# A change to a kernel

A Trainium2 kernel in Tile for eight cores. Each change is traced through the code before it is run; then its result is given, and at the end why.

## The inputs

From the reference program:

~~~python
D_MODEL = 2048
BATCH = 1
SEQ = 256
DEPTH = 1
N_MIXERS = 3
N_HEADS = 16
HEAD_DIM = D_MODEL // N_HEADS
D_FF = 4 * D_MODEL
CONV_WIDTH = 31
MOBA_BLOCK = 256
MOBA_TOPK = 3
MOBA_Q_CHUNK = 16
FOX_Q_BLOCK = 128
NORM_EPS = 1e-6
NEG_INF = -1e30
LAYER_MIXERS = tuple(i % N_MIXERS for i in range(DEPTH))
N_CONV = LAYER_MIXERS.count(0)
N_MOBA = LAYER_MIXERS.count(1)
N_FOX = LAYER_MIXERS.count(2)
kernel_name = 'hybrid_conv_moba_fox_decoder'
_drawn_inputs = setup_float32
def setup_float32(seed: int = 0) -> dict:
    key = jax.random.key(0)
    ks = iter(jax.random.split(key, 32))
    d = D_MODEL
    sd = d ** -0.5
    return {
        'x': _normal(next(ks), (BATCH, SEQ, d), 1.0),
        'c': _normal(next(ks), (BATCH, d), 1.0),
        'norm1_g': 1.0 + _normal(next(ks), (DEPTH, d), 0.02),
        'norm2_g': 1.0 + _normal(next(ks), (DEPTH, d), 0.02),
        'mod_w': _normal(next(ks), (DEPTH, d, 6 * d), 0.5 * sd),
        'mod_b': _normal(next(ks), (DEPTH, 6 * d), 0.02),
        'mlp_w1': _normal(next(ks), (DEPTH, d, D_FF), sd),
        'mlp_w2': _normal(next(ks), (DEPTH, D_FF, d), D_FF ** -0.5),
        'conv_w_in': _normal(next(ks), (N_CONV, d, 2 * d), sd),
        'conv_b_in': _normal(next(ks), (N_CONV, 2 * d), 0.02),
        'conv_dw_w': _normal(next(ks), (N_CONV, CONV_WIDTH, d), CONV_WIDTH ** -0.5),
        'conv_dw_b': _normal(next(ks), (N_CONV, d), 0.02),
        'conv_ln_g': 1.0 + _normal(next(ks), (N_CONV, d), 0.02),
        'conv_ln_b': _normal(next(ks), (N_CONV, d), 0.02),
        'conv_w_out': _normal(next(ks), (N_CONV, d, d), sd),
        'conv_b_out': _normal(next(ks), (N_CONV, d), 0.02),
        'moba_w_qkv': _normal(next(ks), (N_MOBA, d, 3 * d), sd),
        'moba_q_g': 1.0 + _normal(next(ks), (N_MOBA, HEAD_DIM), 0.02),
        'moba_k_g': 1.0 + _normal(next(ks), (N_MOBA, HEAD_DIM), 0.02),
        'moba_w_o': _normal(next(ks), (N_MOBA, d, d), sd),
        'fox_w_in': _normal(next(ks), (N_FOX, d, 4 * d + N_HEADS), sd),
        'fox_b_f': 2.0 + _normal(next(ks), (N_FOX, N_HEADS), 0.5),
        'fox_q_g': 1.0 + _normal(next(ks), (N_FOX, HEAD_DIM), 0.02),
        'fox_k_g': 1.0 + _normal(next(ks), (N_FOX, HEAD_DIM), 0.02),
        'fox_w_o': _normal(next(ks), (N_FOX, d, d), sd),
    }
def setup_float32(seed=0):
    import zlib
    import numpy as np
    out = dict(_drawn_inputs(seed))
    spreads = {}
    factors = {'norm1_g': 4.607,
     'norm2_g': 3.335,
     'conv_b_in': 4.783,
     'conv_ln_g': 4.246,
     'conv_ln_b': 4.767,
     'conv_b_out': 2.942,
     'conv_dw_b': 7.004}
    for name, (base, spread) in spreads.items():
        noise = np.random.default_rng([zlib.crc32(name.encode()), seed]).standard_normal(out[name].shape)
        drawn = base * np.exp(spread * noise) if base else spread * noise
        out[name] = jnp.asarray(drawn.astype(out[name].dtype))
    for name, factor in factors.items():
        out[name] = (out[name] * factor).astype(out[name].dtype)
    return out
def setup_inputs():
    return {k: jnp.asarray(v).astype(jnp.bfloat16) for k, v in setup_float32(0).items()}
~~~

## The kernel

This version passes the check below.

~~~python
from concourse import mybir
import concourse.bass as bass
from concourse.masks import make_identity
BF = mybir.dt.bfloat16
F32 = mybir.dt.float32
AF = mybir.ActivationFunctionType
OP = mybir.AluOpType
AX = mybir.AxisListType
GROUPS = [list(range(8))]
ALL = ("core_a", "core_b", "hbm")
TAPS = 31
EPS = 1e-6
R_DW, R_BIN, R_MODB, R_N1, R_N2, R_DWB, R_LNG, R_LNB, R_BOUT, NROWS = 0, 31, 33, 39, 40, 41, 42, 43, 44, 45
def input_shard_spec():
    return {
        "x": (None, None, ALL),
        "norm1_g": (None, ALL),
        "norm2_g": (None, ALL),
        "conv_dw_w": (None, None, ALL),
        "conv_dw_b": (None, ALL),
        "conv_ln_g": (None, ALL),
        "conv_ln_b": (None, ALL),
        "conv_b_out": (None, ALL),
        "conv_w_out": (None, None, ALL),
        "mlp_w1": (None, None, ALL),
        "mlp_w2": (None, ALL, None),
    }
def sync_dep(tc, frm, to, reason):
    tc.add_manual_dep(
        frm.ins, to.ins.name,
        mybir.DependencyInfo(mybir.DependencyClass.Sync, mybir.DependencyReason.DATA),
        reason=reason,
    )
def kernel(tc, ins, outs):
    ET = mybir.EngineType
    with (
        tc.sbuf_pool(name="wts", bufs=1) as wp,
        tc.sbuf_pool(name="act", bufs=1) as ap,
        tc.sbuf_pool(name="tmp", bufs=2) as tp,
        tc.psum_pool(name="acc", bufs=6) as accp,
        tc.psum_pool(name="misc", bufs=2) as mp,
        tc.manual_schedule(engines={ET.PE, ET.Activation, ET.DVE, ET.Pool, ET.SP}),
    ):
        build(tc, ins, outs[0], wp, ap, tp, accp, mp)
def build(tc, ins, out, wp, ap, tp, accp, mp):
    nc = tc.nc
    V, A, T, P, S = nc.vector, nc.scalar, nc.tensor, nc.gpsimd, nc.sync
    if True:
        def acc(name):
            return accp.tile([128, 512], F32, tag="acc", name=name)
        def misc(name, dt=F32, cols=512):
            return mp.tile([128, cols], dt, tag="misc", name=name)
        def small(name, n=2):
            return ap.tile([128, n], F32, name=name)
        x_own = ap.tile([128, 2, 256], BF, name="x_own")
        c_row = ap.tile([16, 128], BF, name="c_row")
        crow = ap.tile([33, 256], BF, name="crow")
        crow1 = ap.tile([7, 256], BF, name="crow1")
        crow2 = ap.tile([5, 256], BF, name="crow2")
        A.dma_start(out=x_own[:], in_=ins["x"][0].rearrange("(b p) d -> p b d", p=128))
        A.dma_start(out=c_row[:], in_=ins["c"][0].rearrange("(k p) -> k p", p=128))
        pid = S.partition_id()
        dummy = small("dummy", 1)
        V.memset(dummy[:], 0.0)
        A.activation(dummy[:], dummy[:], AF.Silu)
        ident = ap.tile([128, 128], BF, name="ident")
        make_identity(nc, ident[:])
        zero16 = ap.tile([128, 256], BF, name="zero16")
        V.memset(zero16[:], 0.0)
        cpad = ap.tile([128, 16, 32], BF, name="cpad")
        V.memset(cpad[:], 0.0)
        ones_c = ap.tile([128, 1], BF, name="ones_c")
        V.memset(ones_c[:], 1.0 / 2048)
        ones16 = ap.tile([128, 256], BF, name="ones16")
        V.memset(ones16[:], 1.0)
        one16 = ap.tile([128, 1], BF, name="one16")
        V.memset(one16[:], 1.0)
        u_pad = ap.tile([128, 2, 288], BF, name="u_pad")
        V.memset(u_pad[:], 0.0)
        hs = ap.tile([128, 2, 258], BF, name="hs")
        V.memset(hs[:, :, 257:258], 0.0)
        shpad = ap.tile([128, 16, 32], BF, name="shpad")
        V.memset(shpad[:], 0.0)
        identf = ap.tile([128, 128], F32, name="identf")
        V.tensor_copy(identf[:], ident[:])
        id32 = ap.tile([128, 32], BF, name="id32")
        with nc.allow_low_precision("a 0/1 pattern"):
            V.tensor_reduce(id32[:], ident[:].rearrange("p (j c) -> p c j", j=4), AX.X, OP.add)
        sel = ap.tile([128, 4, 32], BF, name="sel")
        V.tensor_copy(sel[:], ident[:].rearrange("p (g c) -> p g c", g=4))
        modSC = wp.tile([128, 16, 256], BF, tag="ma", name="modSC")
        modSH = wp.tile([128, 16, 256], BF, tag="mb", name="modSH")
        w_in = wp.tile([128, 16, 2, 256], BF, tag="w16", name="w_in")
        w_out = wp.tile([128, 16, 256], BF, name="w_out")
        modG1 = wp.tile([128, 16, 256], BF, name="modG1")
        w1 = wp.tile([128, 16, 1024], BF, name="w1")
        mw = ins["mod_w"][0].rearrange("(k p) n -> p k n", p=128)
        loads = []
        LIMIT = 3 * 512 * 1024
        def load(dst, src, gate=None):
            d = S.dma_start(out=dst, in_=src)
            n = 2
            for e in dst.shape:
                n *= e
            tot = n
            for dd, m in reversed(loads):
                tot += m
                if tot > LIMIT:
                    sync_dep(tc, d, dd, "throttle")
                    break
            if gate is not None:
                sync_dep(tc, d, gate, "exchange first")
            loads.append((d, n))
            return d
        def load_mod(dst, chunk, gate=None):
            for q in range(2):
                load(dst[:, 8 * q:8 * q + 8, :], mw[:, 8 * q:8 * q + 8, bass.ds(pid * 256 + 2048 * chunk, 256)],
                     gate if q == 0 else None)
        wi = ins["conv_w_in"][0].rearrange("(k p) (h n) -> p k h n", p=128, h=2)
        def load_win(k0, k1, gate=None):
            for h in range(2):
                load(w_in[:, k0:k1, h, :], wi[:, k0:k1, h, bass.ds(pid * 256, 256)], gate)
                gate = None
        wo = ins["conv_w_out"][0].rearrange("(k p) n -> p k n", p=128)
        w1r = ins["mlp_w1"][0].rearrange("(k p) n -> p k n", p=128)
        w1v = w1r.rearrange("p (r i) n -> p i r n", i=2)
        w1t = w1.rearrange("p (r i) n -> p i r n", i=2)
        w2r = ins["mlp_w2"][0].rearrange("(k p) n -> p k n", p=128)
        load_mod(modSC, 1)
        S.dma_start(out=crow1[0:6, :],
                    in_=ins["mod_b"][0].rearrange("(j d) -> j d", j=6)[:, bass.ds(pid * 256, 256)])
        S.dma_start(out=crow1[6:7, :], in_=ins["norm1_g"][:, :])
        load_win(0, 2)
        S.dma_start(out=crow[R_DW:R_DW + 31, :], in_=ins["conv_dw_w"][0])
        S.dma_start(out=crow[R_BIN:R_BIN + 2, :],
                    in_=ins["conv_b_in"][0].rearrange("(j d) -> j d", j=2)[:, bass.ds(pid * 256, 256)])
        ex = ap.tile([128, 4096], BF, name="ex")
        xT_all = ex.rearrange("p (r j t) -> p r j t", r=8, j=2)
        v_all = ex.rearrange("p (j r t) -> p j r t", r=8, j=2)
        o_all = ex.rearrange("p (q r t) -> p q r t", r=8, q=2)
        sx_all = ap.tile([128, 8, 2], F32, name="sx_all")
        m_all = ap.tile([128, 8, 2], F32, name="m_all")
        sh_all = ap.tile([128, 8, 2], F32, name="sh_all")
        ln_all = ap.tile([128, 8, 4], F32, name="ln_all")
        h_all = ap.tile([128, 2, 8, 258], BF, name="h_all")
        s2_all = ap.tile([128, 8, 2], F32, name="s2_all")
        recv = ap.tile([128, 2, 8, 256], BF, name="recv")
        with tc.collective(
            replica_groups=GROUPS, sems=20,
            shared_outs=[ex[:], sx_all[:], m_all[:], sh_all[:], ln_all[:], h_all[:], s2_all[:], recv[:]],
        ) as cc:
            sems = list(cc.sems)
            def gather(dst, src, pattern="R p f -> S p R f"):
                sem = sems.pop(0)
                n = cc.remote_dma_broadcast_einops(dst, src, remote_sem=sem, repeat=pattern)
                cc.wait_inc(sem, n, acquire=[dst])
            def warm(n, pool=misc):
                ps = pool("warm")
                for _ in range(n):
                    T.matmul(ps[:, 0:256], lhsT=ident[:], rhs=zero16[:], start=True, stop=True)
            def mv_part(ps, w, n, lhs, ks):
                for k in ks:
                    g = k % 4
                    T.matmul(ps[32 * g:32 * g + 32, 0:n], lhsT=lhs[:, k, :], rhs=w[:, k, 0:n],
                             start=(k < 4), stop=(k >= 12), tile_position=(0, 32 * g))
            rows_op = [None]
            def mv_rows(ps, n, name):
                rows = tp.tile([128, 256], BF, tag="mrows3", name="mr_" + name, bufs=3)
                rows_op[0] = A.copy(rows[:, 0:n], ps[:, 0:n])
                return rows
            def mv_cols(rows, n, name, pool=misc):
                cp = pool("mc_" + name)
                for b in range(n // 128):
                    T.matmul(cp[:, b:b + 1], lhsT=rows[:, 128 * b:128 * b + 128], rhs=one16[:], start=True, stop=True)
                return cp
            def row_bcast(ps, col0, col):
                T.transpose(ps[:, col0:col0 + 128], col.to_broadcast([128, 128]), identf[:])
            def rstd_cols(dst, mean_sq, name):
                t = small("rt_" + name)
                V.tensor_scalar(t[:], mean_sq, EPS, None, OP.add)
                A.activation(t[:], t[:], AF.Sqrt)
                V.reciprocal(dst, t[:])
            warm(8)
            sx = small("sx")
            junk = ap.tile([128, 256], F32, name="junk")
            for b in range(2):
                A.activation(junk[:], x_own[:, b, :], AF.Square, scale=2048 ** -0.5, accum_out=sx[:, b:b + 1])
            gather(sx_all[:], sx[:])
            xT = ap.tile([128, 2, 256], BF, name="xT")
            xps = misc("xps", BF, 1024)
            for j in range(2):
                for b in range(2):
                    T.transpose(xps[:, 256 * j + 128 * b:256 * j + 128 * b + 128],
                                x_own[:, b, 128 * j:128 * j + 128], ident[:])
            cps = misc("cps", BF, 1024)
            T.transpose(cps[:, 0:16], c_row[:], ident[0:16, 0:16])
            A.activation(cpad[:, :, 0], cps[:, 0:16], AF.Silu)
            A.activation(dummy[:], dummy[:], AF.Sqrt)
            V.tensor_copy(xT[:], xps[:, 0:512].rearrange("p (j t) -> p j t", j=2))
            gather(xT_all[:].rearrange("p r j t -> p r (j t)"), xT[:].rearrange("p j t -> p (j t)"))
            ccol = ap.tile([128, 2, NROWS], F32, name="ccol")
            def con(row, j=None):
                return ccol[:, :, row] if j is None else ccol[:, j, row:row + 1]
            def const_cols(rows, n, r0, name):
                kps = misc("kps_" + name, BF, 1024)
                for j in range(2):
                    T.transpose(kps[:, 64 * j:64 * j + n], rows[:, 128 * j:128 * j + 128], ident[0:n, 0:n])
                V.tensor_copy(ccol[:, :, r0:r0 + n], kps[:, 0:128].rearrange("p (j n) -> p j n", j=2)[:, :, 0:n])
            warm(6)
            ps = misc("mv_sc1")
            mv_part(ps, modSC, 256, cpad, range(8))
            warm(4)
            const_cols(crow1, 7, R_MODB, "1")
            mv_part(ps, modSC, 256, cpad, range(8, 16))
            m1 = small("m1")
            V.tensor_scalar(m1[:], con(R_MODB + 1), 1.0, None, OP.add)
            sc1r = mv_rows(ps, 256, "sc1")
            sxt = small("sxt")
            V.tensor_reduce(sxt[:], sx_all[:].rearrange("p r b -> p b r"), AX.X, OP.add)
            r1 = small("r1")
            rstd_cols(r1[:], sxt[:], "x")
            A.activation(dummy[:], dummy[:], AF.Sigmoid)
            mA = mv_cols(sc1r, 256, "sc1")
            rps = misc("rps")
            for b in range(2):
                row_bcast(rps, 128 * b, r1[:, b:b + 1])
            mcol = small("mcol")
            ma_op = V.tensor_tensor(mcol[:], mA[:, 0:2], m1[:], OP.add)
            V.tensor_tensor(mcol[:], mcol[:], con(R_N1), OP.mult)
            gather(m_all[:], mcol[:])
            rstd1 = ap.tile([128, 256], F32, name="rstd1")
            V.tensor_copy(rstd1[:], rps[:, 0:256])
            load_win(2, 5, ma_op)
            load_win(5, 8)
            load_win(8, 10)
            load_mod(modSH, 0)
            load_win(10, 12)
            load_win(12, 14)
            load_win(14, 16)
            for r, n in ((R_N2, "norm2_g"), (R_DWB, "conv_dw_b"),
                         (R_LNG, "conv_ln_g"), (R_LNB, "conv_ln_b"), (R_BOUT, "conv_b_out")):
                S.dma_start(out=crow2[r - 40:r - 39, :], in_=ins[n][:, :])
            warm(8)
            xg = ap.tile([128, 8, 2, 256], BF, name="xg")
            for r in range(8):
                for j in range(2):
                    V.scalar_tensor_tensor(xg[:, r, j, :], xT_all[:, r, j, :], m_all[:, r, j:j + 1], rstd1[:],
                                           OP.mult, OP.mult)
            u_ps = {}
            for j in range(2):
                for h in range(2):
                    u_ps[h, j] = acc(f"u{h}{j}")
            def s1(j, h, k):
                T.matmul(u_ps[h, j][:, 0:256], lhsT=w_in[:, k, h, 128 * j:128 * j + 128],
                         rhs=xg[:, k // 2, k % 2, :], start=(k == 0), stop=False)
            def s1_k(ks):
                for k in ks:
                    for j in range(2):
                        for h in range(2):
                            s1(j, h, k)
            s1_k(range(5))
            const_cols(crow, 33, R_DW, "0")
            diag = ap.tile([128, 2, 32, 32], BF, name="diag")
            P.memset(diag[:, :, TAPS, :], 0.0)
            for j in range(2):
                P.tensor_tensor(diag[:, j, 0:TAPS], id32[:].unsqueeze(1).to_broadcast([128, TAPS, 32]),
                                ccol[:, j, R_DW:R_DW + TAPS].unsqueeze(2).to_broadcast([128, TAPS, 32]), OP.mult)
            s1_k(range(5, 10))
            ps = misc("mv_sh1")
            mv_part(ps, modSH, 256, cpad, range(16))
            sh1r = mv_rows(ps, 256, "sh1")
            sh_rows = rows_op[0]
            mS = mv_cols(sh1r, 256, "sh1")
            shcol = small("shcol")
            sh_op = V.tensor_tensor(shcol[:], mS[:, 0:2], con(R_MODB + 0), OP.add)
            gather(sh_all[:], shcol[:])
            V.tensor_copy(shpad[:, :, 0], sh_all[:].rearrange("p r j -> p (r j)"))
            s1_k(range(10, 14))
            const_cols(crow2, 5, R_N2, "2")
            win_f = w_in[:].rearrange("p k h n -> p k (h n)")
            bps = misc("bps")
            mv_part(bps, win_f, 512, shpad, range(16))
            brow = tp.tile([128, 512], BF, tag="mrows", name="mr_b")
            A.copy(brow[:], bps[:])
            for j in range(2):
                for h in (1, 0):
                    for k in range(14, 16):
                        s1(j, h, k)
            for j in range(2):
                for h in (1, 0):
                    T.matmul(u_ps[h, j][:, 0:256], lhsT=brow[:, 256 * h + 128 * j:256 * h + 128 * j + 128],
                             rhs=ones16[:], start=False, stop=True)
            for q in range(2):
                load(w_out[:, 8 * q:8 * q + 8, :], wo[:, 8 * q:8 * q + 8, :], sh_rows if q == 0 else None)
            load_mod(modG1, 2)
            modB = [wp.tile([128, 16, 256], BF, tag=("ma", "mb")[q], name=f"modB{q}") for q in range(2)]
            load_mod(modB[0], 4)
            def load_w1(i, r0, r1, gate=None):
                return load(w1t[:, i, r0:r1, :], w1v[:, i, r0:r1, :], gate)
            sg = [ap.tile([128, 256], F32, name=f"sg{j}") for j in range(2)]
            for j in range(2):
                A.activation(sg[j][:], u_ps[1, j][:, 0:256], AF.Sigmoid, bias=con(R_BIN + 1, j))
            A.activation(dummy[:], dummy[:], AF.Sqrt)
            pts = []
            for j in range(2):
                V.scalar_tensor_tensor(u_pad[:, j, 30:286], u_ps[0, j][:, 0:256], con(R_BIN, j), sg[j][:],
                                       OP.add, OP.mult)
                cps = [(misc if j == 1 and i > 1 else acc)(f"cp{j}{i}") for i in range(4)]
                for s in range(8):
                    for i in range(4):
                        T.matmul(cps[i][:, 0:259], lhsT=diag[32 * i:32 * i + 32, j, 4 * s:4 * s + 4, :],
                                 rhs=u_pad[32 * i:32 * i + 32, j, 4 * s:4 * s + 259],
                                 start=(s == 0), stop=(s == 7), tile_position=(32 * i, 0))
                pt = ap.tile([128, 4, 260], BF, name=f"pt{j}")
                pts.append((pt, cps))
            vf = ap.tile([128, 2, 256], F32, name="vf")
            v16 = ap.tile([128, 2, 256], BF, name="v16")
            q16 = ap.tile([128, 2, 256], BF, name="q16")
            st_ps = acc("st_ps")
            def evac_conv(j):
                pt, cps = pts[j]
                for i in range(4):
                    (A.copy if i % 2 == 0 else V.tensor_copy)(pt[:, i, 0:259], cps[i][:, 0:259])
            def combine(j):
                pt = pts[j][0]
                cv = [acc(f"cv{j}{b}") for b in range(2)]
                for b in range(2):
                    for g in range(4):
                        for i in range(4):
                            T.matmul(cv[b][32 * i:32 * i + 32, 0:128], lhsT=sel[:, g, :],
                                     rhs=pt[:, i, g + 128 * b:g + 128 * b + 128],
                                     start=(g == 0), stop=(g == 3), tile_position=(0, 32 * i))
                return cv
            def squares(j, cv):
                for b in range(2):
                    V.tensor_scalar(v16[:, j, 128 * b:128 * b + 128], cv[b][:, 0:128], con(R_DWB, j), None, OP.add)
                    c = 1 - b
                    q_op = A.activation(q16[:, j, 128 * c:128 * c + 128], cv[c][:, 0:128], AF.Square,
                                        bias=con(R_DWB, j))
                return q_op
            def stats(j):
                for s, b in ((0, 0), (1, 1), (0, 1), (1, 0)):
                    src, cidx = (v16, q16)[s], 2 * s + b
                    T.matmul(st_ps[:, cidx:cidx + 1], lhsT=src[:, j, 128 * b:128 * b + 128], rhs=ones_c[:],
                             start=(j == 0 and cidx == 0), stop=(j == 1), skip_group_check=True)
            evac_conv(0)
            evac_conv(1)
            cv0 = combine(0)
            squares(0, cv0)
            cv1 = combine(1)
            stats(0)
            q_op = squares(1, cv1)
            stats(1)
            st = small("st", 4)
            st_op = V.tensor_copy(st[:], st_ps[:, 0:4])
            gather(ln_all[:], st[:])
            for j, cv in enumerate((cv0, cv1)):
                for b in range(2):
                    A.activation(vf[:, j, 128 * b:128 * b + 128], cv[b][:, 0:128], AF.Identity, bias=con(R_DWB, j))
            load_mod(modB[1], 3, q_op)
            mvp = []
            def mod_mm(w, n):
                ps = acc("mv_" + n)
                mv_part(ps, w, 256, cpad, range(16))
                mvp.append((ps, n))
            mod_mm(modG1, "g1")
            warm(2, acc)
            lt = small("lt", 4)
            V.tensor_reduce(lt[:], ln_all[:].rearrange("p r b -> p b r"), AX.X, OP.add)
            mu2 = small("mu2")
            V.tensor_tensor(mu2[:], lt[:, 0:2], lt[:, 0:2], OP.mult)
            var = small("var")
            V.tensor_tensor(var[:], lt[:, 2:4], mu2[:], OP.subtract)
            V.tensor_scalar(var[:], var[:], 0.0, EPS, OP.max, OP.add)
            sd = small("sd")
            A.activation(sd[:], var[:], AF.Sqrt)
            A.activation(dummy[:], dummy[:], AF.Silu)
            lps = misc("lps")
            for b in range(2):
                row_bcast(lps, 128 * b, lt[:, b:b + 1])
            warm(3, acc)
            z = [ap.tile([128, 256], F32, name=f"z{j}") for j in range(2)]
            rl = small("rl")
            V.reciprocal(rl[:], sd[:])
            lps2 = misc("lps2")
            for b in range(2):
                row_bcast(lps2, 128 * b, rl[:, b:b + 1])
            mod_mm(modB[0], "sc2")
            warm(6, acc)
            mod_mm(modB[1], "sh2")
            for j in range(2):
                V.tensor_tensor(z[j][:], vf[:, j, :], lps[:, 0:256], OP.subtract)
            vT = ap.tile([128, 2, 256], BF, name="vT")
            for j in range(2):
                V.scalar_tensor_tensor(z[j][:], z[j][:], con(R_LNG, j), lps2[:, 0:256], OP.mult, OP.mult)
                v_op = A.activation(vT[:, j, :], z[j][:], AF.Silu, bias=con(R_LNB, j))
                if j == 0:
                    gate = v_op
                gather(v_all[:, j], vT[:, j, :])
            load_w1(0, 0, 3, gate)
            rows = [mv_rows(ps, 256, n) for ps, n in mvp]
            mcs = [mv_cols(r, 256, n, acc) for r, (ps, n) in zip(rows[:2], mvp)]
            g1p = small("g1p")
            V.scalar_tensor_tensor(g1p[:], mcs[0][:, 0:2], 1.0, con(R_MODB + 2), OP.add, OP.add)
            gb = small("gb")
            V.tensor_tensor(gb[:], g1p[:], con(R_BOUT), OP.mult)
            sc2 = small("sc2")
            V.tensor_tensor(sc2[:], mcs[1][:, 0:2], con(R_MODB + 4), OP.add)
            gs2 = small("gs2")
            V.scalar_tensor_tensor(gs2[:], sc2[:], 1.0, con(R_N2), OP.add, OP.mult)
            gg = small("gg")
            V.tensor_tensor(gg[:], g1p[:], gs2[:], OP.mult)
            xb = ap.tile([128, 2, 256], F32, name="xb")
            xbg = ap.tile([128, 2, 256], F32, name="xbg")
            for i in range(2):
                V.tensor_scalar(xb[:, i, :], xT[:, i, :], gb[:, i:i + 1], None, OP.add)
                V.tensor_scalar(xbg[:, i, :], xT[:, i, :], gb[:, i:i + 1], gs2[:, i:i + 1], OP.add, OP.mult)
            y_ps = [acc(f"y{i}") for i in range(2)]
            def wout_mm(i, j, r):
                return T.matmul(y_ps[i][:, 0:256], lhsT=w_out[:, 2 * r + j, 128 * i:128 * i + 128], rhs=v_all[:, j, r, :],
                         start=(j == 0 and r == 0), stop=(j == 1 and r == 7))
            for i in range(2):
                for j in range(2):
                    for r in range(8):
                        y_op = wout_mm(i, j, r)
                    if i == 0 and j == 0:
                        mS2 = mv_cols(rows[2], 256, "sh2")
                        V.tensor_tensor(hs[:, :, 256], mS2[:, 0:2], con(R_MODB + 3), OP.add)
                if i == 0:
                    gate = y_op
            x1T = ap.tile([128, 2, 256], F32, name="x1T")
            s2_ps = misc("s2_ps")
            for i in range(2):
                h_op = V.scalar_tensor_tensor(hs[:, i, 0:256], y_ps[i][:, 0:256], gg[:, i:i + 1], xbg[:, i, :],
                                              OP.mult, OP.add)
                gather(h_all[:, i], hs[:, i, :])
            load_w1(0, 3, 5, gate)
            load_w1(0, 5, 8)
            for q in range(4):
                load_w1(1, 2 * q, 2 * q + 2)
            w2t = [wp.tile([128, 4, 2048], BF, tag=("w16", "w2b")[q], name=f"w2_{q}") for q in range(2)]
            modG2 = wp.tile([128, 16, 256], BF, tag="ma", name="modG2")
            for f in range(8):
                load(w2t[f // 4][:, f % 4, :], w2r[:, f, :])
            load_mod(modG2, 5)
            u2 = ap.tile([128, 8, 256], BF, name="u2")
            def w1_mm(ps, f, i, r, start, stop):
                T.matmul(ps[:, 0:257], lhsT=w1[:, 2 * r + i, 128 * f:128 * f + 128], rhs=h_all[:, i, r, 0:257],
                         start=start, stop=stop)
            rstd2 = ap.tile([128, 256], F32, name="rstd2")
            def w1_post(ps, f):
                b = tp.tile([128, 1], F32, tag="b1", name="b1")
                z = tp.tile([128, 256], F32, tag="z1", name="z1")
                V.tensor_copy(b[:], ps[:, 256:257])
                V.tensor_tensor(z[:], ps[:, 0:256], rstd2[:], OP.mult)
                V.tensor_scalar(z[:], z[:], b[:], 0.0, OP.add, OP.max)
                A.activation(u2[:, f, :], z[:], AF.Square)
            f_ps = [acc(f"f{f}") for f in range(6)]
            def w1_even(rs):
                for r in rs:
                    for f in range(6):
                        w1_mm(f_ps[f], f, 0, r, r == 0, False)
            w1_even(range(3))
            for i in range(2):
                V.scalar_tensor_tensor(x1T[:, i, :], y_ps[i][:, 0:256], g1p[:, i:i + 1], xb[:, i, :], OP.mult, OP.add)
                sq = tp.tile([128, 256], BF, tag="sq", name="sq")
                A.activation(sq[:], x1T[:, i, :], AF.Square)
                for b in range(2):
                    T.matmul(s2_ps[:, 2 * i + b:2 * i + b + 1], lhsT=sq[:, 128 * b:128 * b + 128], rhs=ones_c[:],
                             start=True, stop=True)
            s2 = small("s2")
            V.tensor_copy(s2[:], s2_ps[:, 0:2])
            V.tensor_tensor(s2[:], s2[:], s2_ps[:, 2:4], OP.add)
            gather(s2_all[:], s2[:])
            w1_even(range(3, 6))
            x1t = ap.tile([128, 2, 256], F32, name="x1t")
            for b in range(2):
                xp = misc("xp")
                for i in range(2):
                    T.transpose(xp[:, 128 * i:128 * i + 128], x1T[:, i, 128 * b:128 * b + 128], identf[:])
                V.tensor_copy(x1t[:, b, :], xp[:, 0:256])
            w1_even(range(6, 8))
            for r in range(6):
                for f in range(6):
                    w1_mm(f_ps[f], f, 1, r, False, False)
            s2t = small("s2t")
            V.tensor_reduce(s2t[:], s2_all[:].rearrange("p r b -> p b r"), AX.X, OP.add)
            r2 = small("r2")
            rstd_cols(r2[:], s2t[:], "2")
            r2ps = misc("r2ps")
            for b in range(2):
                row_bcast(r2ps, 128 * b, r2[:, b:b + 1])
            V.tensor_copy(rstd2[:], r2ps[:, 0:256])
            for f in range(6):
                for r in (6, 7):
                    w1_mm(f_ps[f], f, 1, r, False, r == 7)
                w1_post(f_ps[f], f)
            for f in range(6, 8):
                ps = acc(f"f{f}")
                for i in range(2):
                    for r in range(8):
                        w1_mm(ps, f, i, r, i == 0 and r == 0, i == 1 and r == 7)
                w1_post(ps, f)
            part = ap.tile([128, 2, 8, 256], BF, name="part")
            w2v = [w[:].rearrange("p k (s c) -> p k s c", s=8) for w in w2t]
            def w2_mm(ps, f, b, s0, ns, c0, nc_):
                T.matmul(ps if isinstance(ps, bass.AP) else ps[:], lhsT=u2[:, f, 128 * b:128 * b + 128],
                         rhs=w2v[f // 4][:, f % 4, s0:s0 + ns, c0:c0 + nc_], start=(f == 0), stop=(f == 7))
            def evac(n, dst, ps):
                (A.copy if n % 2 == 0 else V.tensor_copy)(dst, ps)
            def send_piece(b, c0, n):
                sem = sems.pop(0)
                rv, pt_ = recv[:, b, :, c0:c0 + n], part[:, b, :, c0:c0 + n]
                inc = cc.remote_dma_broadcast_einops(rv, pt_, remote_sem=sem, rearrange="R p S f -> S p R f")
                cc.wait_inc(sem, inc, acquire=[rv])
            def finish_piece(b, c0, n, total=None):
                if total is None:
                    sp = acc("sum")
                    for r in range(8):
                        T.matmul(sp[:, 0:n], lhsT=ident[:], rhs=recv[:, b, r, c0:c0 + n],
                                 start=(r == 0), stop=(r == 7))
                    total = sp[:, 0:n]
                ft = tp.tile([128, 256], F32, tag="ft", name="ft")
                V.tensor_tensor(ft[:, 0:n], total, g2b[:, c0:c0 + n], OP.mult)
                fo = tp.tile([128, 256], BF, tag="fo", name="fo", bufs=4)
                op = V.tensor_tensor(fo[:, 0:n], ft[:, 0:n], x1t[:, b, c0:c0 + n], OP.add)
                gather(o_all[:, b, :, c0:c0 + n], fo[:, 0:n])
                return op
            def store(b, r0=0, r1=8):
                r = slice(r0, r1)
                return S.dma_start(out=out[0, 128 * b:128 * b + 128, :].rearrange("p (r c) -> p r c", r=8)[:, r],
                                   in_=o_all[:, b, r])
            def evac_piece(ps, c0, n):
                for g in range(2):
                    evac(g if c0 == 192 else 0, part[:, 1, 4 * g:4 * g + 4, c0:c0 + n],
                         ps[g][:, 0:4 * n].rearrange("p (s c) -> p s c", s=4))
                send_piece(1, c0, n)
            ps0 = [acc(f"o0{g}") for g in range(4)]
            for f in range(8):
                for g in range(4):
                    w2_mm(ps0[g], f, 0, 2 * g, 2, 0, 256)
            for g in range(4):
                evac(g, part[:, 0, 2 * g:2 * g + 2, :].rearrange("p s c -> p (s c)"), ps0[g][:])
            send_piece(0, 0, 256)
            def b1_mm(ps, g, c0, n, fs=range(8)):
                for f in fs:
                    w2_mm(ps[g][:, 0:4 * n], f, 1, 4 * g, 4, c0, n)
            ps = [acc(f"o1a{g}") for g in range(2)]
            b1_mm(ps, 0, 0, 128, range(5))
            gps = misc("mv_g2")
            mv_part(gps, modG2, 256, cpad, range(16))
            g2r = mv_rows(gps, 256, "g2")
            b1_mm(ps, 0, 0, 128, range(5, 8))
            mG2 = mv_cols(g2r, 256, "g2")
            g2p = small("g2p")
            V.scalar_tensor_tensor(g2p[:], mG2[:, 0:2], 1.0, con(R_MODB + 5), OP.add, OP.add)
            b1_mm(ps, 1, 0, 128, range(4))
            g2ps = misc("g2ps")
            for i in range(2):
                row_bcast(g2ps, 128 * i, g2p[:, i:i + 1])
            sums = [ap.tile([128, 256], F32, name=f"sum{e}") for e in range(2)]
            for e, eng, r0, r1 in ((0, P, 0, 3), (1, V, 3, 8)):
                eng.tensor_tensor(sums[e][:], recv[:, 0, r0, :], recv[:, 0, r0 + 1, :], OP.add)
                for r in range(r0 + 2, r1):
                    eng.tensor_tensor(sums[e][:], sums[e][:], recv[:, 0, r, :], OP.add)
            g2b = ap.tile([128, 256], F32, name="g2b")
            V.tensor_copy(g2b[:], g2ps[:, 0:256])
            V.tensor_tensor(sums[1][:], sums[0][:], sums[1][:], OP.add)
            b1_mm(ps, 1, 0, 128, range(4, 8))
            evac_piece(ps, 0, 128)
            finish_piece(0, 0, 256, sums[1][:])
            store(0, 0, 4)
            for c0 in (128, 192):
                ps = [acc(f"o1_{c0}_{g}") for g in range(2)]
                for g in range(2):
                    b1_mm(ps, g, c0, 64)
                evac_piece(ps, c0, 64)
            finish_piece(1, 0, 128)
            b_op = finish_piece(1, 128, 64)
            warm(8)
            finish_piece(1, 192, 64)
            sync_dep(tc, store(0, 4, 8), b_op, "exchanges first")
            store(1)
~~~

## The check

Each version is built for the chip and then run in the instruction-level simulator with its race detector on. The run must end, and the outputs must be finite and agree with the reference within bounds. A version can fail by a data race, a semaphore race, a deadlock, NaN or inf, wrong values, a read of memory that it has not written, or a refusal by the build. The simulator fills memory that was never written with NaN and refuses most reads of bytes that still belong to an earlier tile. Tile gives a tile its slot at its first write; tiles of one tag take their slots in the order in which the code first writes them, while other ready work may be reordered; a deadlock over slots is found when the kernel is built.

## Change 1, to the kernel above

~~~diff
--- before.py
+++ after.py
@@ -96,8 +96,7 @@
         w1 = wp.tile([128, 16, 1024], BF, name="w1")
         mw = ins["mod_w"][0].rearrange("(k p) n -> p k n", p=128)
         loads = []
-        LIMIT = 3 * 512 * 1024
-        def load(dst, src, gate=None):
+        def load(dst, src, gate=None, limit=1536):
             d = S.dma_start(out=dst, in_=src)
             n = 2
             for e in dst.shape:
@@ -105,7 +104,7 @@
             tot = n
             for dd, m in reversed(loads):
                 tot += m
-                if tot > LIMIT:
+                if tot > limit * 1024:
                     sync_dep(tc, d, dd, "throttle")
                     break
             if gate is not None:
@@ -122,6 +121,7 @@
                 load(w_in[:, k0:k1, h, :], wi[:, k0:k1, h, bass.ds(pid * 256, 256)], gate)
                 gate = None
         wo = ins["conv_w_out"][0].rearrange("(k p) n -> p k n", p=128)
+        A.dma_start(out=w_out[:, 0:2, :], in_=wo[:, 0:2, :])
         w1r = ins["mlp_w1"][0].rearrange("(k p) n -> p k n", p=128)
         w1v = w1r.rearrange("p (r i) n -> p i r n", i=2)
         w1t = w1.rearrange("p (r i) n -> p i r n", i=2)
@@ -146,7 +146,7 @@
         s2_all = ap.tile([128, 8, 2], F32, name="s2_all")
         recv = ap.tile([128, 2, 8, 256], BF, name="recv")
         with tc.collective(
-            replica_groups=GROUPS, sems=20,
+            replica_groups=GROUPS, sems=24,
             shared_outs=[ex[:], sx_all[:], m_all[:], sh_all[:], ln_all[:], h_all[:], s2_all[:], recv[:]],
         ) as cc:
             sems = list(cc.sems)
@@ -161,8 +161,9 @@
             def mv_part(ps, w, n, lhs, ks):
                 for k in ks:
                     g = k % 4
-                    T.matmul(ps[32 * g:32 * g + 32, 0:n], lhsT=lhs[:, k, :], rhs=w[:, k, 0:n],
-                             start=(k < 4), stop=(k >= 12), tile_position=(0, 32 * g))
+                    op = T.matmul(ps[32 * g:32 * g + 32, 0:n], lhsT=lhs[:, k, :], rhs=w[:, k, 0:n],
+                                  start=(k < 4), stop=(k >= 12), tile_position=(0, 32 * g))
+                return op
             rows_op = [None]
             def mv_rows(ps, n, name):
                 rows = tp.tile([128, 256], BF, tag="mrows3", name="mr_" + name, bufs=3)
@@ -176,10 +177,7 @@
             def row_bcast(ps, col0, col):
                 T.transpose(ps[:, col0:col0 + 128], col.to_broadcast([128, 128]), identf[:])
             def rstd_cols(dst, mean_sq, name):
-                t = small("rt_" + name)
-                V.tensor_scalar(t[:], mean_sq, EPS, None, OP.add)
-                A.activation(t[:], t[:], AF.Sqrt)
-                V.reciprocal(dst, t[:])
+                P.tensor_scalar(dst, mean_sq, EPS, -0.5, OP.add, OP.pow)
             warm(8)
             sx = small("sx")
             junk = ap.tile([128, 256], F32, name="junk")
@@ -195,7 +193,7 @@
             cps = misc("cps", BF, 1024)
             T.transpose(cps[:, 0:16], c_row[:], ident[0:16, 0:16])
             A.activation(cpad[:, :, 0], cps[:, 0:16], AF.Silu)
-            A.activation(dummy[:], dummy[:], AF.Sqrt)
+            A.activation(dummy[:], dummy[:], AF.Sigmoid)
             V.tensor_copy(xT[:], xps[:, 0:512].rearrange("p (j t) -> p j t", j=2))
             gather(xT_all[:].rearrange("p r j t -> p r (j t)"), xT[:].rearrange("p j t -> p (j t)"))
             ccol = ap.tile([128, 2, NROWS], F32, name="ccol")
@@ -219,7 +217,6 @@
             V.tensor_reduce(sxt[:], sx_all[:].rearrange("p r b -> p b r"), AX.X, OP.add)
             r1 = small("r1")
             rstd_cols(r1[:], sxt[:], "x")
-            A.activation(dummy[:], dummy[:], AF.Sigmoid)
             mA = mv_cols(sc1r, 256, "sc1")
             rps = misc("rps")
             for b in range(2):
@@ -267,7 +264,8 @@
                                 ccol[:, j, R_DW:R_DW + TAPS].unsqueeze(2).to_broadcast([128, TAPS, 32]), OP.mult)
             s1_k(range(5, 10))
             ps = misc("mv_sh1")
-            mv_part(ps, modSH, 256, cpad, range(16))
+            sh_mm = mv_part(ps, modSH, 256, cpad, range(13))
+            mv_part(ps, modSH, 256, cpad, range(13, 16))
             sh1r = mv_rows(ps, 256, "sh1")
             sh_rows = rows_op[0]
             mS = mv_cols(sh1r, 256, "sh1")
@@ -290,17 +288,18 @@
                 for h in (1, 0):
                     T.matmul(u_ps[h, j][:, 0:256], lhsT=brow[:, 256 * h + 128 * j:256 * h + 128 * j + 128],
                              rhs=ones16[:], start=False, stop=True)
-            for q in range(2):
-                load(w_out[:, 8 * q:8 * q + 8, :], wo[:, 8 * q:8 * q + 8, :], sh_rows if q == 0 else None)
+            load(w_out[:, 2:5, :], wo[:, 2:5, :], sh_mm)
+            load(w_out[:, 5:8, :], wo[:, 5:8, :], sh_rows)
+            load(w_out[:, 8:16, :], wo[:, 8:16, :])
             load_mod(modG1, 2)
             modB = [wp.tile([128, 16, 256], BF, tag=("ma", "mb")[q], name=f"modB{q}") for q in range(2)]
             load_mod(modB[0], 4)
-            def load_w1(i, r0, r1, gate=None):
-                return load(w1t[:, i, r0:r1, :], w1v[:, i, r0:r1, :], gate)
+            def load_w1(i, r0, r1, gate=None, limit=1536):
+                return load(w1t[:, i, r0:r1, :], w1v[:, i, r0:r1, :], gate, limit)
             sg = [ap.tile([128, 256], F32, name=f"sg{j}") for j in range(2)]
             for j in range(2):
                 A.activation(sg[j][:], u_ps[1, j][:, 0:256], AF.Sigmoid, bias=con(R_BIN + 1, j))
-            A.activation(dummy[:], dummy[:], AF.Sqrt)
+            A.activation(dummy[:], dummy[:], AF.Silu)
             pts = []
             for j in range(2):
                 V.scalar_tensor_tensor(u_pad[:, j, 30:286], u_ps[0, j][:, 0:256], con(R_BIN, j), sg[j][:],
@@ -357,49 +356,50 @@
             for j, cv in enumerate((cv0, cv1)):
                 for b in range(2):
                     A.activation(vf[:, j, 128 * b:128 * b + 128], cv[b][:, 0:128], AF.Identity, bias=con(R_DWB, j))
-            load_mod(modB[1], 3, q_op)
-            mvp = []
+            for q in range(4):
+                load(modB[1][:, 4 * q:4 * q + 4, :], mw[:, 4 * q:4 * q + 4, bass.ds(pid * 256 + 2048 * 3, 256)],
+                     q_op if q == 0 else None, 768)
             def mod_mm(w, n):
                 ps = acc("mv_" + n)
                 mv_part(ps, w, 256, cpad, range(16))
-                mvp.append((ps, n))
-            mod_mm(modG1, "g1")
-            warm(2, acc)
+                return ps
+            g1ps = mod_mm(modG1, "g1")
+            g1r = mv_rows(g1ps, 256, "g1")
             lt = small("lt", 4)
             V.tensor_reduce(lt[:], ln_all[:].rearrange("p r b -> p b r"), AX.X, OP.add)
-            mu2 = small("mu2")
-            V.tensor_tensor(mu2[:], lt[:, 0:2], lt[:, 0:2], OP.mult)
+            lps = misc("lps")
+            for b in range(2):
+                row_bcast(lps, 128 * b, lt[:, b:b + 1])
             var = small("var")
-            V.tensor_tensor(var[:], lt[:, 2:4], mu2[:], OP.subtract)
-            V.tensor_scalar(var[:], var[:], 0.0, EPS, OP.max, OP.add)
-            sd = small("sd")
-            A.activation(sd[:], var[:], AF.Sqrt)
-            A.activation(dummy[:], dummy[:], AF.Silu)
-            lps = misc("lps")
-            for b in range(2):
-                row_bcast(lps, 128 * b, lt[:, b:b + 1])
-            warm(3, acc)
+            for b in range(2):
+                V.scalar_tensor_tensor(var[:, b:b + 1], lt[:, b:b + 1], lt[:, b:b + 1], lt[:, 2 + b:3 + b],
+                                       OP.mult, OP.subtract)
+            V.tensor_scalar(var[:], var[:], -1.0, 0.0, OP.mult, OP.max)
+            rl = small("rl")
+            P.tensor_scalar(rl[:], var[:], EPS, -0.5, OP.add, OP.pow)
+            sc2ps = mod_mm(modB[0], "sc2")
+            sc2r = mv_rows(sc2ps, 256, "sc2")
+            lps2 = misc("lps2")
+            for b in range(2):
+                row_bcast(lps2, 128 * b, rl[:, b:b + 1])
             z = [ap.tile([128, 256], F32, name=f"z{j}") for j in range(2)]
-            rl = small("rl")
-            V.reciprocal(rl[:], sd[:])
-            lps2 = misc("lps2")
-            for b in range(2):
-                row_bcast(lps2, 128 * b, rl[:, b:b + 1])
-            mod_mm(modB[0], "sc2")
-            warm(6, acc)
-            mod_mm(modB[1], "sh2")
             for j in range(2):
                 V.tensor_tensor(z[j][:], vf[:, j, :], lps[:, 0:256], OP.subtract)
             vT = ap.tile([128, 2, 256], BF, name="vT")
-            for j in range(2):
-                V.scalar_tensor_tensor(z[j][:], z[j][:], con(R_LNG, j), lps2[:, 0:256], OP.mult, OP.mult)
-                v_op = A.activation(vT[:, j, :], z[j][:], AF.Silu, bias=con(R_LNB, j))
-                if j == 0:
-                    gate = v_op
-                gather(v_all[:, j], vT[:, j, :])
-            load_w1(0, 0, 3, gate)
-            rows = [mv_rows(ps, 256, n) for ps, n in mvp]
-            mcs = [mv_cols(r, 256, n, acc) for r, (ps, n) in zip(rows[:2], mvp)]
+            halves = [slice(128 * b, 128 * b + 128) for b in range(2)]
+            v_ops = []
+            for b in range(2):
+                t = halves[b]
+                for j in range(2):
+                    V.scalar_tensor_tensor(z[j][:, t], z[j][:, t], con(R_LNG, j), lps2[:, t], OP.mult, OP.mult)
+                    v_ops.append(A.activation(vT[:, j, t], z[j][:, t], AF.Silu, bias=con(R_LNB, j)))
+                    gather(v_all[:, j, :, t], vT[:, j, t])
+            load_w1(0, 0, 1, v_ops[2], 1024)
+            mcs = [mv_cols(r, 256, n, acc) for r, n in ((g1r, "g1"), (sc2r, "sc2"))]
+            warm(4, acc)
+            sh2ps = mod_mm(modB[1], "sh2")
+            sh2r = mv_rows(sh2ps, 256, "sh2")
+            warm(4, acc)
             g1p = small("g1p")
             V.scalar_tensor_tensor(g1p[:], mcs[0][:, 0:2], 1.0, con(R_MODB + 2), OP.add, OP.add)
             gb = small("gb")
@@ -413,39 +413,45 @@
             xb = ap.tile([128, 2, 256], F32, name="xb")
             xbg = ap.tile([128, 2, 256], F32, name="xbg")
             for i in range(2):
-                V.tensor_scalar(xb[:, i, :], xT[:, i, :], gb[:, i:i + 1], None, OP.add)
+                A.activation(xb[:, i, :], xT[:, i, :], AF.Identity, bias=gb[:, i:i + 1])
                 V.tensor_scalar(xbg[:, i, :], xT[:, i, :], gb[:, i:i + 1], gs2[:, i:i + 1], OP.add, OP.mult)
-            y_ps = [acc(f"y{i}") for i in range(2)]
-            def wout_mm(i, j, r):
-                return T.matmul(y_ps[i][:, 0:256], lhsT=w_out[:, 2 * r + j, 128 * i:128 * i + 128], rhs=v_all[:, j, r, :],
-                         start=(j == 0 and r == 0), stop=(j == 1 and r == 7))
-            for i in range(2):
+            x1T = ap.tile([128, 2, 256], F32, name="x1T")
+            sq = ap.tile([128, 2, 256], BF, name="sq")
+            gates = []
+            for b in range(2):
+                t = halves[b]
+                y_ps = [acc(f"y{b}{i}") if b == 0 else misc(f"y{b}{i}") for i in range(2)]
                 for j in range(2):
-                    for r in range(8):
-                        y_op = wout_mm(i, j, r)
-                    if i == 0 and j == 0:
-                        mS2 = mv_cols(rows[2], 256, "sh2")
-                        V.tensor_tensor(hs[:, :, 256], mS2[:, 0:2], con(R_MODB + 3), OP.add)
-                if i == 0:
-                    gate = y_op
-            x1T = ap.tile([128, 2, 256], F32, name="x1T")
-            s2_ps = misc("s2_ps")
-            for i in range(2):
-                h_op = V.scalar_tensor_tensor(hs[:, i, 0:256], y_ps[i][:, 0:256], gg[:, i:i + 1], xbg[:, i, :],
-                                              OP.mult, OP.add)
-                gather(h_all[:, i], hs[:, i, :])
-            load_w1(0, 3, 5, gate)
-            load_w1(0, 5, 8)
-            for q in range(4):
-                load_w1(1, 2 * q, 2 * q + 2)
+                    for i in range(2):
+                        for r in range(8):
+                            y_op = T.matmul(y_ps[i][:, 0:128], lhsT=w_out[:, 2 * r + j, 128 * i:128 * i + 128],
+                                            rhs=v_all[:, j, r, t], start=(j == 0 and r == 0), stop=(j == 1 and r == 7))
+                        gates.append(y_op)
+                if b == 0:
+                    mS2 = mv_cols(sh2r, 256, "sh2", acc)
+                    V.tensor_tensor(hs[:, :, 256], mS2[:, 0:2], con(R_MODB + 3), OP.add)
+                for i in range(2):
+                    V.scalar_tensor_tensor(hs[:, i, t], y_ps[i][:, 0:128], gg[:, i:i + 1], xbg[:, i, t],
+                                           OP.mult, OP.add)
+                    c = slice(0, 128) if b == 0 else slice(128, 258)
+                    gather(h_all[:, i, :, c], hs[:, i, c])
+                for i in range(2):
+                    V.scalar_tensor_tensor(x1T[:, i, t], y_ps[i][:, 0:128], g1p[:, i:i + 1], xb[:, i, t],
+                                           OP.mult, OP.add)
+                    A.activation(sq[:, i, t], x1T[:, i, t], AF.Square)
+            load_w1(0, 1, 2, gates[1], 1024)
+            for r in range(2, 8):
+                load_w1(0, r, r + 1, None, 1024)
+            for r in range(8):
+                load_w1(1, r, r + 1, None, 1024)
             w2t = [wp.tile([128, 4, 2048], BF, tag=("w16", "w2b")[q], name=f"w2_{q}") for q in range(2)]
             modG2 = wp.tile([128, 16, 256], BF, tag="ma", name="modG2")
             for f in range(8):
                 load(w2t[f // 4][:, f % 4, :], w2r[:, f, :])
             load_mod(modG2, 5)
             u2 = ap.tile([128, 8, 256], BF, name="u2")
-            def w1_mm(ps, f, i, r, start, stop):
-                T.matmul(ps[:, 0:257], lhsT=w1[:, 2 * r + i, 128 * f:128 * f + 128], rhs=h_all[:, i, r, 0:257],
+            def w1_mm(ps, f, i, r, start, stop, c0=0, c1=257):
+                T.matmul(ps[:, c0:c1], lhsT=w1[:, 2 * r + i, 128 * f:128 * f + 128], rhs=h_all[:, i, r, c0:c1],
                          start=start, stop=stop)
             rstd2 = ap.tile([128, 256], F32, name="rstd2")
             def w1_post(ps, f):
@@ -455,34 +461,38 @@
                 V.tensor_tensor(z[:], ps[:, 0:256], rstd2[:], OP.mult)
                 V.tensor_scalar(z[:], z[:], b[:], 0.0, OP.add, OP.max)
                 A.activation(u2[:, f, :], z[:], AF.Square)
+            NF, R0 = 7, 2
             f_ps = [acc(f"f{f}") for f in range(6)]
-            def w1_even(rs):
-                for r in rs:
+            for c0, c1 in ((0, 128), (128, 257)):
+                for r in range(R0):
                     for f in range(6):
-                        w1_mm(f_ps[f], f, 0, r, r == 0, False)
-            w1_even(range(3))
+                        w1_mm(f_ps[f], f, 0, r, r == 0, False, c0, c1)
+            s2_ps = misc("s2_ps")
             for i in range(2):
-                V.scalar_tensor_tensor(x1T[:, i, :], y_ps[i][:, 0:256], g1p[:, i:i + 1], xb[:, i, :], OP.mult, OP.add)
-                sq = tp.tile([128, 256], BF, tag="sq", name="sq")
-                A.activation(sq[:], x1T[:, i, :], AF.Square)
                 for b in range(2):
-                    T.matmul(s2_ps[:, 2 * i + b:2 * i + b + 1], lhsT=sq[:, 128 * b:128 * b + 128], rhs=ones_c[:],
+                    T.matmul(s2_ps[:, 2 * i + b:2 * i + b + 1], lhsT=sq[:, i, 128 * b:128 * b + 128], rhs=ones_c[:],
                              start=True, stop=True)
             s2 = small("s2")
             V.tensor_copy(s2[:], s2_ps[:, 0:2])
             V.tensor_tensor(s2[:], s2[:], s2_ps[:, 2:4], OP.add)
             gather(s2_all[:], s2[:])
-            w1_even(range(3, 6))
+            f_ps.append(misc("f6"))
+            for r in range(R0):
+                w1_mm(f_ps[6], 6, 0, r, r == 0, False)
+            def w1_tiles(i, rs):
+                for r in rs:
+                    for f in range(NF):
+                        w1_mm(f_ps[f], f, i, r, False, False)
+            w1_tiles(0, range(R0, 5))
             x1t = ap.tile([128, 2, 256], F32, name="x1t")
             for b in range(2):
                 xp = misc("xp")
                 for i in range(2):
                     T.transpose(xp[:, 128 * i:128 * i + 128], x1T[:, i, 128 * b:128 * b + 128], identf[:])
                 V.tensor_copy(x1t[:, b, :], xp[:, 0:256])
-            w1_even(range(6, 8))
-            for r in range(6):
-                for f in range(6):
-                    w1_mm(f_ps[f], f, 1, r, False, False)
+                w1_tiles(0, range(5 + b, 6 + b))
+            w1_tiles(0, range(7, 8))
+            w1_tiles(1, range(6))
             s2t = small("s2t")
             V.tensor_reduce(s2t[:], s2_all[:].rearrange("p r b -> p b r"), AX.X, OP.add)
             r2 = small("r2")
@@ -491,11 +501,11 @@
             for b in range(2):
                 row_bcast(r2ps, 128 * b, r2[:, b:b + 1])
             V.tensor_copy(rstd2[:], r2ps[:, 0:256])
-            for f in range(6):
+            for f in range(NF):
                 for r in (6, 7):
                     w1_mm(f_ps[f], f, 1, r, False, r == 7)
                 w1_post(f_ps[f], f)
-            for f in range(6, 8):
+            for f in range(NF, 8):
                 ps = acc(f"f{f}")
                 for i in range(2):
                     for r in range(8):
~~~

### Trace

1. The diff, in order.
 - `load`, `load_w1`: a per-call `limit` in KiB replaces `LIMIT`.
 - `A.dma_start(out=w_out[:, 0:2, :]...)`: an early ACT-queue load of rows 0 and 1.
 - `sems=24`, from 20.
 - `mv_part` returns its last op; the sh1 product is split into `range(13)` and `range(13, 16)`.
 - `rstd_cols`: one GpSimd `tensor_scalar` with add, then pow; dummy activations altered.
 - `w_out` loads become 2:5, 5:8, 8:16 with gates `sh_mm`, `sh_rows`, none.
 - modB[1] in four pieces; `g1r`, `sc2r`, `sh2r` copied early (tag mrows3).
 - Layer-norm variance by `scalar_tensor_tensor`; `rl` by pow.
 - `vT` and its gathers in four pieces (2 token halves by 2 j).
 - y by token halves: `y0i` in acc, `y1i` in misc; h gathers in four pieces; `sq` becomes one act tile.
 - w1 loads one row pair at a time.
 - `w1_mm` takes columns `c0:c1`; the first R0=2 values of r run in two column halves; a seventh f bank is held in misc.

2. Semaphores. Does `sems.pop(0)` run out? The gathers are sx, xT, m, sh, ln (5), v (4), h (4), s2 (1), which is 14. `send_piece` runs 4 times and the gather in `finish_piece` 4 times. The total is 22, within 24, so this closes.

3. Loads. `w_out` rows 0:2, 2:5, 5:8 and 8:16 tile 0..15 exactly, and `wo` is defined before the new A load. modB[1] covers 4q:4q+4 for q=0..3. w1 with i=0 covers r=0, 1, 2..7, and with i=1 covers r=0..7. Nothing that is read is left unloaded.
 Can a gate loop back? `v_ops[2]` (b=1, j=0) needs `rl` and the ln exchange, not a later S load. `gates[1]` is the j=1 product of half 0; it needs `w_out`, modB[1] and v, all issued earlier. `sh_mm` needs modSH, which is earlier as well. No cycle appears.

4. The new arithmetic. `var[:, b]` = lt_b * lt_b - lt_{2+b}, which is mu squared minus the mean square. Times -1 and max 0 gives the variance, and `(var + EPS) ** -0.5` is the reciprocal deviation. The base is at least 1e-6, so no NaN arises. The operands of `P.tensor_scalar` are `sxt`, `var`, `s2t` and the destinations `r1`, `rl`, `r2`, all SBUF tiles. The GpSimd ban on PSUM is therefore not touched. The Trainium skill does not say whether pow is offered there; no printed line refuses it.
 `xb` by Identity with bias `gb[:, i:i+1]` equals the old add.

5. Row tiles of mrows3, three slots: sc1, sh1, g1, sc2, sh2, g2. `sc2r` needs sc1's slot, whose last reader `mv_cols(sc1r...)` is far earlier. `sh2r` needs sh1's slot, also read earlier. g2 follows the `mcs` read of `g1r`. Closed.

6. Slots in acc (6). Before `mod_mm(modG1)` the live tiles are st_ps and four cv, so g1 is the sixth. sc2 waits for st_ps, whose reader `V.tensor_copy(st...)` is earlier. The cv tiles are freed by the `vf` activations, which precede the `g1r` copy on A. Later come mc_g1, mc_sc2, warm, sh2, warm, y00, y01 and mc_sh2, whose readers do not wait on later PE work. f0..f5 need y00, y01 and mc_sh2 freed; the half-0 `hs` and `x1T` operations on V do that before any dependence on f.

7. Slots in misc (2). y10 and y11 need lps and lps2, read by the z operations beforehand. s2_ps follows once half 1's `x1T` has read y1. f6 then holds one slot until `w1_post(f_ps[6], 6)`. Do xp (twice) and r2ps starve? Each xp is read by `V.tensor_copy(x1t[:, b, :]...)` and r2ps by the rstd2 copy, before f6 is released. Allocation is from free slots, so the other slot serves all three in turn. No deadlock here.
 f7 is taken from acc after `w1_post` of f0, so that closes too.

8. Exchanges in halves. `gather(v_all[:, j, :, t], vT[:, j, t])` runs after the two writes of `vT[:, j, t]`. For h, half 0 sends columns 0:128 and half 1 sends 128:258. Column 256 is written by V from `mS2` in the b=0 trip, before the gather of 128:258, and 257 was zeroed at the start. `h_all` columns 0:257 are covered. Could v_all overwrite xT_all (both in `ex`) on a slower core? A core sends v only after receiving all ln statistics, which each core sends after its conv, hence after its `xg` reads. Closed.

9. The first w1 products. The code:
 `for c0, c1 in ((0, 128), (128, 257)):` / `for r in range(R0):` / `w1_mm(f_ps[f], f, 0, r, r == 0, False, c0, c1)`.
 By hand for f=0, whose bank holds 257 fp32 columns:
 - c0=0, r=0: start=True on 0:128. The bits of the bank are cleared, 0:128 is written and its bits set.
 - c0=0, r=1: start=False, 0:128 is added. It holds r0+r1.
 - c0=128, r=0: start=True on 128:257.
 - c0=128, r=1: start=False, 128:257 is added.
 Does the second start touch columns 0:128? The Trainium skill's PSUM page says that a `first_mm` matmul clears the written bits of the whole 2 KiB bank on each quadrant its output touches, whichever columns it writes. The output spans 128 partitions, so all four quadrants are cleared. The data in 0:128 stays; its bits become clear.

10. What follows in that bank. `w1_tiles(0, range(R0, 5))` issues r=2 with columns 0:257 and start=False. Columns 128:257 have their bits set and add. Columns 0:128 have clear bits, so by the same page the product overwrites. The sum r0+r1 of i=0 is lost for tokens 0..127, in f=0..5. Every later r (3..7, then i=1) adds onto the shortened sum.
 Is order able to save it? TensorE matmuls start and complete in program order, and the text fixes this order, so the loss happens on every core and every schedule.
 The seventh bank: `w1_mm(f_ps[6], 6, 0, r, r == 0, False)` uses 0:257 with a single start, and f7 likewise, so these two are right.

11. Size of the error. Each row pair holds 256 of the 2048 contraction inputs through two i blocks of 128. Losing i=0 for r=0 and 1 drops 256 of 2048 terms in six of eight hidden blocks on each core, for half the tokens. About an eighth of the preactivation variance is missing before relu and square, and the result feeds `w2` directly. Values stay finite. Column 256, the shift column read into `b`, keeps all terms.

12. Could something be met earlier? `skip_group_check=True` stands in `stats`, where a bank shares several open groups; the new w1 matmuls carry no such flag, and half 1 opens a group while half 0's is still open. What that check refuses is not printed, so a refusal is possible but not shown. `s2_ps` columns each use start and stop at once, and nothing accumulates there later, so their clearing does no harm. `y_ps` has one start per bank.

13. Weighing. Slots, semaphores, gates and exchange regions close. The certain fault is the second start in each of f0..f5, which turns the next full-width matmul into an overwrite on columns 0:128. A refusal by the group check ranks second, since its rule is unseen. The forecast is wrong, finite values.

Verdict before the run: it gives wrong values (chance of passing: 4 in 100).

### Result

The version was refused by the build.

~~~text
AssertionError: tensor_scalar on nc.gpsimd: op0=add and op1=pow must each be one of bypass, add, subtract, mult, max, min, is_equal, is_gt, is_ge, is_le, is_lt, the Pool engine's TENSOR_SCALAR op set (neuron-cc: NCC_IXCG966 "Instruction engine check failed (Pool)"; a bit-vector op pair is a Vector-engine-only form there, NCC_IBIR766). not_equal and the bit-vector ops run on nc.vector.tensor_scalar; divide, pow, mod and abs_max on neither engine's tensor_scalar
~~~

## Trying a fix

The message refuses `tensor_scalar` on `nc.gpsimd` with op0=add and op1=pow, and adds that neither engine's `tensor_scalar` takes pow. Two added lines have that pair: the `P.tensor_scalar` in `rstd_cols` (serving `r1` and `r2`) and the one writing `rl`. Moving them to V would be refused too. A repair can supply (mean + EPS) to the power -0.5 from other operations: add, `Sqrt`, reciprocal, as the kernel had it, at both places. The build stopped there, so the fault of steps 9 and 10 was still hidden: the second start in each of f0 to f5 clears the bits of columns 0:128. One zero product with the only start, over 0:257, has to open each bank, and every half product then adds.

~~~diff
--- before.py
+++ after.py
@@ -178,5 +178,8 @@
                 T.transpose(ps[:, col0:col0 + 128], col.to_broadcast([128, 128]), identf[:])
             def rstd_cols(dst, mean_sq, name):
-                P.tensor_scalar(dst, mean_sq, EPS, -0.5, OP.add, OP.pow)
+                t = small("rt_" + name)
+                V.tensor_scalar(t[:], mean_sq, EPS, None, OP.add)
+                A.activation(t[:], t[:], AF.Sqrt)
+                V.reciprocal(dst, t[:])
             warm(8)
             sx = small("sx")
@@ -377,5 +380,5 @@
             V.tensor_scalar(var[:], var[:], -1.0, 0.0, OP.mult, OP.max)
             rl = small("rl")
-            P.tensor_scalar(rl[:], var[:], EPS, -0.5, OP.add, OP.pow)
+            rstd_cols(rl[:], var[:], "l")
             sc2ps = mod_mm(modB[0], "sc2")
             sc2r = mv_rows(sc2ps, 256, "sc2")
@@ -464,8 +467,10 @@
             NF, R0 = 7, 2
             f_ps = [acc(f"f{f}") for f in range(6)]
+            for f in range(6):
+                T.matmul(f_ps[f][:, 0:257], lhsT=zero16[:, 0:128], rhs=u_pad[:, 0, 0:257], start=True, stop=False)
             for c0, c1 in ((0, 128), (128, 257)):
                 for r in range(R0):
                     for f in range(6):
-                        w1_mm(f_ps[f], f, 0, r, r == 0, False, c0, c1)
+                        w1_mm(f_ps[f], f, 0, r, False, False, c0, c1)
             s2_ps = misc("s2_ps")
             for i in range(2):
~~~

No pow remains, and the three reciprocal deviations use operations that the passing kernel already built. The zero weights times the finite `u_pad` write exact zeros and set the bits of columns 0:257, so both halves and all later products add. `zero16` and `u_pad` stay live, and f0 to f5 are still first written in order. The open risks are an unseen rule of the group check about partial columns, and a slot or exchange fault that the refusal hid. Passing is more likely than not. Chance of passing: 77 in 100.

The patched version passed the check.

The run confirms that add, `Sqrt` and reciprocal build at all three places and that the outputs agree; the patched version was not run on a chip. It cures the refusal. It gives up taking these roots off ScalarE. No run tested the `w1` hunks alone, so their need rests on the PSUM rule. By that rule `start=(c0 == 0 and r == 0)` would also serve, without six zero products; how the group check takes it is unseen.

## Why change 1 failed

The rule that decides comes from the message: an engine's `tensor_scalar` takes only ops of its own set, and `pow` is in neither engine's set. The kernel before the change used `AF.Sqrt` followed by `V.reciprocal`, so it issued no `pow`.

The second fault rests on the Trainium skill's PSUM page: a `first_mm` clears the written bits of the whole bank in the quadrants it touches, and a later product without it overwrites where the bit is clear. The earlier kernel had one start for each bank of f0 to f5, over 0:257, which protected them. No run showed this fault by itself.

On a chip. The build refuses this version, so no program exists and nothing reaches a chip.

The trace in hindsight. Step 4 reached the exact instruction and let it go: "no printed line refuses it." That closes on the absence of a rule. Of the engine's rules it tested only the ban on PSUM operands, although the pair `OP.add, OP.pow` was new on Pool; the Pool `tensor_tensor` calls in the printed kernel use only `OP.mult` and `OP.add`, and none of its Pool calls is a `tensor_scalar`. The printed code showed the pair as new and unproven, though not the list itself.

Steps 9 and 10 name a second fault, and by the skill's PSUM page that reasoning holds. The refusal came before any product ran, and the patched version mended both faults at once, so no run shows the second one alone. Step 12's doubt about the group check stays open for a second start in a bank whose group is still open on the same partitions, since the patched version gives each of f0 to f5 only one start. Step 13 ranked the second start as certain and first, so the forecast of wrong values missed the refusal.

Step 11's count holds: 2 ranks of 128 inputs each make 256 of 2048. Three smaller statements need correcting, and no conclusion changes. In step 1, each new `w1` load brings one block of 128 rows, for one r and one i, not a row pair. In step 3, `gates.append(y_op)` stands inside the loop over i, so `gates[1]` is the product with j=0 and i=1 of half 0, not the j=1 product. In step 8, `vT[:, j, t]` is written once, by the Silu activation, not twice.

To carry over. When a change moves arithmetic to another engine, check each ALU op of the new instruction against that engine's op set for that instruction form, and count an unproven op such as `pow` in a Pool `tensor_scalar` as an open build risk rather than a closed one.
